# A change to a kernel

A Trainium2 kernel in Tile. Each change is traced through the code before it is run; then its result is given, and at the end why.

## The inputs

From the reference program:

~~~python
D_MODEL = 1024
BATCH = 1
SEQ = 256
DEPTH = 2
N_HEADS = 16
HEAD_DIM = D_MODEL // N_HEADS
MOBA_BLOCK = 256
MOBA_TOPK = 3
Q_CHUNK = 32
ROPE_THETA = 10000.0
RWKV_HEAD = 64
RWKV_HEADS = D_MODEL // RWKV_HEAD
DECAY_LORA = 64
AAA_LORA = 64
GATE_LORA = 128
LNX_EPS = 64e-5
D_FF = ((8 * D_MODEL // 3 + 127) // 128) * 128
CONV_WIDTH = 3
N_MIXERS = 2
N_ATTN_LAYERS = (DEPTH + N_MIXERS - 1) // N_MIXERS
N_RWKV_LAYERS = DEPTH // N_MIXERS
RMS_EPS = 1e-6
kernel_name = 'moba_rwkv7_convffn_hybrid'
_first_inputs = setup_inputs
_narrow_inputs = setup_inputs
~~~

The reference program's inputs, by name, type and shape:

~~~text
x: float32 [1, 256, 1024]
norm_mix: float32 [2, 1024]
norm_ffn: float32 [2, 1024]
norm_final: float32 [1024]
attn_w_qkv: float32 [1, 1024, 3072]
attn_w_o: float32 [1, 1024, 1024]
rwkv_mu: float32 [1, 6, 1024]
rwkv_w_rkv: float32 [1, 3, 1024, 1024]
rwkv_w0: float32 [1, 1024]
rwkv_w1: float32 [1, 1024, 64]
rwkv_w2: float32 [1, 64, 1024]
rwkv_a0: float32 [1, 1024]
rwkv_a1: float32 [1, 1024, 64]
rwkv_a2: float32 [1, 64, 1024]
rwkv_g1: float32 [1, 1024, 128]
rwkv_g2: float32 [1, 128, 1024]
rwkv_k_k: float32 [1, 1024]
rwkv_k_a: float32 [1, 1024]
rwkv_r_k: float32 [1, 16, 64]
rwkv_lnx_w: float32 [1, 1024]
rwkv_lnx_b: float32 [1, 1024]
rwkv_w_o: float32 [1, 1024, 1024]
ffn_w_gate: float32 [2, 1024, 2816]
ffn_w_up: float32 [2, 1024, 2816]
ffn_conv_w: float32 [2, 3, 2816]
ffn_conv_b: float32 [2, 2816]
ffn_w_down: float32 [2, 2816, 1024]
~~~

## The kernel

This version passes the check below. Parts that the changes do not touch are left out, as marked.

~~~python
import math
from contextlib import ExitStack, nullcontext
from itertools import chain
import concourse.bass as bass
import concourse.tile as tile
from concourse import mybir
F32 = mybir.dt.float32
F32R = mybir.dt.float32r
I32 = mybir.dt.int32
AF = mybir.ActivationFunctionType
OP = mybir.AluOpType
AX = mybir.AxisListType.X
S, D, H, N, FF = 256, 1024, 16, 64, 2816
KT, FT, C = D // 128, FF // 128, 128
NB = 17
RMS_EPS, LNX_EPS = 1e-6, 64e-5
DEC = math.exp(-0.5)
NEG = -1e30
VEC = {}
_o = 0
for _n, _w in (("mix0", 8), ("mix1", 8), ("ffn0", 8), ("ffn1", 8), ("final", 8), ("mu", 48), ("w0", 8), ("a0", 8),
               ("k_k", 8), ("k_a", 8), ("r_k", 8), ("lnx_w", 8), ("lnx_b", 8), ("cw0", 66), ("cw1", 66),
# ... lines 23 to 25 left out
NVEC = _o
CON = {}
# ... lines 28 to 32 left out
NCON = _o
class Ring:
    def __init__(self, tl, n, width):
        self.tl, self.n, self.w, self.i = tl, n, width, 0
    def next(self):
        i = self.i % self.n
        self.i += 1
        return self.tl[:, i * self.w:(i + 1) * self.w]
def weave(gens, *others):
    gens, others, live = list(gens), list(others), []
    while gens or live or others:
        if gens:
            live.append(gens.pop(0))
        for group in (live, others):
            for g in list(group):
                try:
                    next(g)
                except StopIteration:
                    group.remove(g)
class Trunk:
    def __init__(self, ctx, tc, a):
        self.tc, self.nc, self.a = tc, tc.nc, a
        nc = self.nc
        pool = lambda n, b, **k: ctx.enter_context(tc.tile_pool(name=n, bufs=b, **k))
        self.cst = pool("cst", 1)
        self.rawp = pool("rawp", 4)
        self.wp = pool("wp", 4)
        self.bp = pool("bp", NB)
        self.wk = pool("wk", 2)
        self.psum = pool("psum", 4, space=bass.MemoryType.PSUM)
        self.h = self.cst.tile([128, KT, S], F32, name="h")
        self.con = self.cst.tile([128, NCON], F32, name="con")
        self.vec = self.cst.tile([128, NVEC], F32, name="vec")
        self.eps = self.cst.tile([128, 3], F32, name="eps")
        nc.vector.memset(self.eps[:, 0:1], RMS_EPS)
        nc.vector.memset(self.eps[:, 1:2], LNX_EPS)
    def table(self, func, after):
        self.nc.scalar.activation(self.eps[:, 2:3], after[:, 0:1], func, scale=0.0)
    def b(self, shape, dt=F32, name="b"):
        return self.bp.tile(shape, dt, name=name, tag="b")
    def acc(self, shape):
        return self.psum.tile(shape, F32, name="acc", tag="acc")
    def pt(self, shape):
        return self.psum.tile(shape, F32, name="pt", tag="pt", bufs=2)
    def pu(self, shape):
        return self.psum.tile(shape, F32, name="pu", tag="pu", bufs=2)
    def t1(self, name="t1"):
        return self.wk.tile([128, S], F32, name=name, tag="t1", bufs=4)
    def t2(self, name="t2"):
        return self.wk.tile([128, 2, S], F32, name=name, tag="t2", bufs=3)
    def v(self, name, i):
        o = VEC[name] + i
        return self.vec[:, o:o + 1]
    def c(self, name, lo=0, n=128):
        o = CON[name] + lo
        return self.con[:, o:o + n]
    def raw(self):
        return self.rawp.tile([128, 1024], F32, name="raw")
    def pieces(self, dram, n, own=0, after=False, fine=0):
        for i in range(n):
            raw = self.raw()
            t = (self.b if i >= n - own else self.wp.tile)([128, 2, 1024], F32R, name="whl")
            w = 512 if i < fine else 1024
            for o in range(0, 1024, w):
                r = raw[:, o:o + w]
                with self.tc.issue_after(self.dma.ins) if after else nullcontext():
                    self.dma = self.nc.sync.dma_start(r, dram[i // 2][:, i % 2 * 1024 + o:i % 2 * 1024 + o + w])
                self.split_act(t[:, 0, o:o + w], t[:, 1, o:o + w], r)
            yield t[:, 0], t[:, 1]
    def split_act(self, hi, lo, src):
        return self.nc.scalar.copy(hi, src), self.nc.vector.tensor_sub(lo, src, hi.bitcast(F32))
    def mm3(self, out, lh, ll, rh, rl, start, stop):
        mm = self.nc.tensor.matmul
        mm(out, lhsT=lh, rhs=rh, start=start, stop=False, skip_group_check=True)
        mm(out, lhsT=lh, rhs=rl, start=False, stop=False, skip_group_check=True)
        mm(out, lhsT=ll, rhs=rh, start=False, stop=stop, skip_group_check=True)
    def begin(self, gname, split=True, tok=False):
        self.g, self.tok = gname, tok
        self.ss = self.wk.tile([128, S], F32, name="ss")
        self.xhi = self.xlo = None
        if split:
            self.xhi = self.b([128, KT, S], F32R, "xhi")
            self.xlo = self.b([128, KT, S], F32R, "xlo")
        self.hg = self.b([128, KT, S], name="hg") if gname == "final" else None
    def finish(self, kt):
        nc, h = self.nc, self.h[:, kt]
        if self.xhi is not None:
            g = self.v(self.g, kt)
            nc.scalar.activation(self.xhi[:, kt], h, AF.Identity, scale=g)
            nc.vector.scalar_tensor_tensor(self.xlo[:, kt], h, g, self.xhi[:, kt].bitcast(F32),
                                           op0=OP.mult, op1=OP.subtract)
        if kt == 0:
            nc.scalar.activation(self.ss, h, AF.Square)
        elif kt < 7 or self.tok:
            sq = self.t1("sq")
            nc.scalar.activation(sq, h, AF.Square)
            nc.vector.tensor_add(self.ss, self.ss, sq)
        else:
            self.s7 = self.wk.tile([128, S], F32, name="s7", bufs=1)
            nc.scalar.activation(self.s7, h, AF.Square)
        if self.hg is not None:
            nc.scalar.activation(self.hg[:, kt], h, AF.Copy, scale=self.v(self.g, kt))
    def rstd_tok(self):
        nc = self.nc
        ps = self.pt([128, 2])
        part = [self.ss] if self.tok else [self.ss, self.s7]
        for t in range(2):
            for i, z in enumerate(part):
                nc.tensor.matmul(ps[:, t:t + 1], lhsT=z[:, t * 128:t * 128 + 128], rhs=self.c("mean", 0, 1),
                                 start=t == i == 0, stop=i == len(part) - 1, skip_group_check=True)
        r = self.wk.tile([128, 2], F32, name="rtok")
        nc.scalar.activation(r, ps, AF.Sqrt, bias=self.eps[:, 0:1])
        nc.vector.reciprocal(r, r)
        return r
    def rstd(self):
        r = self.rstd_tok()
        ps = self.pt([128, S])
        for t in range(2):
            self.nc.tensor.transpose(ps[:, t * 128:t * 128 + 128], r[:, t:t + 1].to_broadcast([128, 128]),
                                     self.c("ident"))
        return ps
    def out_proj(self, w, gname, split=True):
        nc = self.nc
        ps = []
        late = []
        for kt in range(KT):
            z = yield
# ... lines 160 to 186 left out
        for lo, n in ((0, 1), (1, 1), (2, 2), (4, 2), (6, 2)):
# ... lines 188 to 193 left out
    def attention(self, nxt="ffn0"):
        nc = self.nc
        xhi, xlo = self.xhi, self.xlo
        V = self.b([128, 2, D], name="V")
# ... lines 198 to 204 left out
        def unit(g, t):
# ... lines 206 to 217 left out
            if rt is None:
                rt = self.rstd_tok()
                self.table(AF.Exp, rt)
                cs = self.wk.tile([128, 2, 2, 64], F32, name="cs", bufs=1)
# ... lines 222 to 247 left out
        def soft(j):
# ... lines 249 to 258 left out
            st = self.wk.tile([128, 4, 2, 2], F32, name="st", bufs=4)
# ... lines 260 to 278 left out
            if j == H // 2 - 1:
                self.table(AF.Sqrt, p[:, 1])
        def mix(kt):
            po = self.pu([128, S])
            for e in range(2):
                hd, o = 2 * kt + e, slice(64 * e, 64 * e + 64)
                vv = slice(hd * 64, hd * 64 + 64)
                p = ptb[hd // 5][:, hd % 5]
                nc.tensor.matmul(po[o], lhsT=V[:, 0, vv], rhs=p[:, :256], start=True, stop=False,
                                 skip_group_check=True)
                nc.tensor.matmul(po[o, 128:], lhsT=V[:, 1, vv], rhs=p[:, 256:], start=False, stop=True,
                                 skip_group_check=True)
            self.split_act(oh[:, kt], ol[:, kt], po)
            return oh[:, kt], ol[:, kt]
        units = chain.from_iterable(unit(g, t) for g, t in ((1, 0), (1, 1), (0, 2), (1, 2)))
        for _ in chain(unit(0, 0), unit(0, 1)):
            pass
        z = []
        def early():
            for _ in range(13):
                yield
            for kt in range(4):
                z.append(mix(kt))
                yield
        oh = self.b([128, KT, S], F32R, "oh")
        ol = self.b([128, KT, S], F32R, "ol")
        weave(chain.from_iterable((soft(j), iter(())) for j in range(H // 2)), units, early())
        wo = self.out_proj(self.pieces(self.a["wo0"], KT, own=4), nxt)
        next(wo)
        for kt in range(KT):
            if kt >= 4:
                z.append(mix(kt))
            wo.send(z[kt])
    def ffn(self, l, nxt, split=True, ahead=iter(())):
        nc = self.nc
        xhi, xlo = self.xhi, self.xlo
        rs = self.wk.tile([128, S], F32, name="rs", bufs=1)
        nc.scalar.copy(rs, self.rstd())
        gb = self.b([128, 3, 2, S + 2], name="gb")
        nc.gpsimd.memset(gb[:, :, :, 0:2], 0.0)
        tmp = Ring(self.b([128, 2048], name="ftmp"), 8, 256)
        hh = [(self.b([128, 8, S], F32R, "hh"), self.b([128, 8, S], F32R, "hl")) for _ in range(3)]
        w = self.pieces(self.a[f"wgu{l}"], 2 * FT)
        for f in range(FT):
            ps = self.acc([128, 2, S])
            for u in range(2):
                hi, lo = next(w)
                for kt in range(KT):
                    k = slice(kt * 128, kt * 128 + 128)
                    self.mm3(ps[:, u], hi[:, k], lo[:, k], xhi[:, kt], xlo[:, kt], kt == 0, kt == 7)
            g = gb[:, f % 3]
            nc.vector.tensor_mul(g[:, :, 2:], ps, rs[:, None, :].to_broadcast([128, 2, S]))
            cw = lambda i: self.v(f"cw{l}", f * 3 + i)
            t = tmp.next()
            nc.scalar.activation(t, g[:, 0, 2:], AF.Identity, scale=cw(2), bias=self.v(f"cb{l}", f))
            nc.vector.scalar_tensor_tensor(t, g[:, 0, 1:S + 1], cw(1), t, op0=OP.mult, op1=OP.add)
            nc.vector.scalar_tensor_tensor(t, g[:, 0, 0:S], cw(0), t, op0=OP.mult, op1=OP.add)
            nc.scalar.activation(t, t, AF.Silu)
            nc.vector.tensor_mul(t, t, g[:, 1, 2:])
            self.split_act(hh[f // 8][0][:, f % 8], hh[f // 8][1][:, f % 8], t)
        self.table(AF.Sqrt, t)
        self.begin(nxt, split)
        w = self.pieces(self.a[f"wd{l}"], FT)
        blk = 0
        for fo in range(KT):
            ps = self.acc([128, S])
            for f in range(FT):
                if blk % 8 == 0:
                    hi, lo = next(w)
                    if blk >= 56 and blk % 16 == 8:
                        next(ahead, None)
                k = slice(blk % 8 * 128, blk % 8 * 128 + 128)
                blk += 1
                self.mm3(ps, hi[:, k], lo[:, k], hh[f // 8][0][:, f % 8], hh[f // 8][1][:, f % 8],
                         f == 0, f == FT - 1)
            nc.vector.tensor_add(self.h[:, fo], self.h[:, fo], ps)
            self.finish(fo)
    def keys_ahead(self):
        for w in self.pieces(self.a["wk"], KT, own=KT, after=True):
            self.ahead.append(w)
            yield
    def rwkv(self, nxt="ffn1"):
        nc, a, tc = self.nc, self.a, self.tc
        mm = nc.tensor.matmul
        ident, sel = self.c("ident"), self.c("sel", 0, 2)
        headr = self.wk.tile([128, 128], F32R, name="headr", bufs=1)
        nc.gpsimd.tensor_copy(headr, self.c("head"))
        wk = self.ahead
        l1 = self.b([128, 2, KT, 128], name="l1")
        nc.sync.dma_start(l1[:, 0], a["w1a1"])
        nc.sync.dma_start(l1[:, 1], a["g1"])
        l1m = self.b([128, KT, 128], name="l1m")
        for o, n in ((0, 1), (64, 4)):
            m = self.vec[:, VEC["mu"] + n * 8:VEC["mu"] + n * 8 + 8, None]
            nc.vector.tensor_mul(l1m[:, :, o:o + 64], l1[:, 0, :, o:o + 64], m.to_broadcast([128, KT, 64]))
        omk = self.wk.tile([128, KT], F32, name="omk", bufs=1)
        nc.vector.tensor_scalar(omk, self.vec[:, VEC["k_a"]:VEC["k_a"] + KT], -1.0, 1.0, op0=OP.mult, op1=OP.add)
        rs = self.rstd()
        self.table(AF.Sigmoid, rs)
        xn = self.b([128, KT, S + 1], name="xn")
        nc.gpsimd.memset(xn[:, :, 0:1], 0.0)
        xx = self.b([128, KT, S], name="xx")
        def mix(dst, n, kt):
            return nc.vector.scalar_tensor_tensor(dst, xx[:, kt], self.v("mu", n * 8 + kt), xn[:, kt, 1:],
                                                  op0=OP.mult, op1=OP.add)
        def hilo():
            return self.b([128, KT, S], F32R, "mhi"), self.b([128, KT, S], F32R, "mlo")
        def mix2(x, n, kt):
            t = self.t1("mx")
            return mix(t, n, kt), *self.split_act(x[0][:, kt], x[1][:, kt], t)
        pwa, pg = self.pt([128, S]), self.pu([128, S])
        def lora(kt):
            nc.vector.scalar_tensor_tensor(xn[:, kt, 1:], self.h[:, kt], self.v("mix1", kt), rs,
                                           op0=OP.mult, op1=OP.mult)
            nc.vector.tensor_sub(xx[:, kt], xn[:, kt, :S], xn[:, kt, 1:])
            mm(pwa, lhsT=l1[:, 0, kt], rhs=xn[:, kt, 1:], start=kt == 0, stop=False)
            t = self.t1("mx")
            mix(t, 5, kt)
            mm(pwa, lhsT=l1m[:, kt], rhs=xx[:, kt], start=False, stop=kt == 7)
            mm(pg, lhsT=l1[:, 1, kt], rhs=t, start=kt == 0, stop=kt == 7)
        xk = hilo()
        pk = []
        def key(fo, kts):
            f = slice(fo * 128, fo * 128 + 128)
            for kt in kts:
                self.mm3(pk[fo // 2][:, fo % 2], wk[kt][0][:, f], wk[kt][1][:, f], xk[0][:, kt], xk[1][:, kt],
                         kt == 0 and fo % 2 == 0, kt == 7)
        KK = self.b([128, KT, S], name="KK")
        A = self.b([128, KT, S], name="A")
        cm = self.b([128, KT, 2, C + 1], name="cm")
        nc.gpsimd.memset(cm[:, :, :, 0:1], 0.0)
        KE = self.b([128, KT, S], name="KE")
        E2 = self.b([128, KT, 2, C], name="E2")
        E1, E2f = cm, E2.rearrange("p k c t -> p k (c t)")
        Bh, Kt, Kh = A, KK, KE
        xv = hilo()
        l2 = self.b([128, 2, D], name="l2")
        nc.sync.dma_start(l2[:, 0], a["w2a2"])
        nc.sync.dma_start(l2[:, 1], a["g2"])
        lt = self.wk.tile([128, S], F32, name="lt", bufs=1)
        gt = self.wk.tile([128, S], F32, name="gt", bufs=1)
        mid = self.wk.tile([128, KT, 2], F32, name="mid", bufs=1)
        fac = self.wk.tile([128, KT], F32, name="fac", bufs=1)
        two = [slice(2 * p, 2 * p + 2) for p in range(4)]
        def rates(p):
            pw, pa = self.pt([128, 2, S]), self.pu([128, 2, S])
            for e in range(2):
                f = slice((2 * p + e) * 128, (2 * p + e) * 128 + 128)
                mm(pw[:, e], lhsT=l2[:64, 0, f], rhs=lt[:64], start=True, stop=True)
                mm(pa[:, e], lhsT=l2[64:, 0, f], rhs=lt[64:], start=True, stop=True)
            sg = [self.t1("sg") for _ in range(2)]
            for e in range(2):
                fo = 2 * p + e
                nc.scalar.activation(sg[e], pw[:, e], AF.Sigmoid, bias=self.v("w0", fo))
                nc.scalar.activation(A[:, fo], pa[:, e], AF.Sigmoid, bias=self.v("a0", fo))
            return sg
        def decays(p, sg):
            j = two[p]
            for e in range(2):
                fo = 2 * p + e
                for c in range(2):
                    nc.vector.tensor_tensor_scan(cm[:, fo, c, 1:], self.c("ones"), sg[e][:, c * C:c * C + C], 0.0,
                                                 op0=OP.mult, op1=OP.add)
                nc.scalar.activation(KE[:, fo], A[:, fo], AF.Identity, scale=self.v("k_a", fo),
                                     bias=omk[:, fo:fo + 1])
            nc.vector.tensor_copy(mid[:, j], cm[:, j, :, C // 2])
            nc.vector.tensor_sub(cm[:, j], cm[:, j], mid[:, j, :, None].to_broadcast([128, 2, 2, C + 1]))
            nc.vector.tensor_add(fac[:, j], cm[:, j, 0, C], mid[:, j, 1])
        def powers(p):
            j = two[p]
            nc.scalar.activation(E2[:, j], cm[:, j, :, 1:], AF.Exp, scale=DEC)
            nc.scalar.activation(cm[:, j], cm[:, j], AF.Exp, scale=-DEC)
        def rated(p):
            nc.vector.tensor_mul(A[:, two[p]], A[:, two[p]], E2f[:, two[p]])
        def sums(dst, x):
            for e in range(2):
                for tt in range(2):
                    mm(dst[:, tt, 2 * e:2 * e + 2], lhsT=x[:, e, tt * 128:tt * 128 + 128], rhs=sel,
                       start=True, stop=True, skip_group_check=True)
        def spread(ps, r):
            for e in range(4):
                for tt in range(2):
                    mm(ps[e % 2 * 64:e % 2 * 64 + 64, e // 2, tt * 128:tt * 128 + 128],
                       lhsT=r[:, tt, e:e + 1].to_broadcast([128, 64]), rhs=ident, start=True, stop=True,
                       skip_group_check=True)
        sqs, rns = {}, {}
        def square_keys(p):
            nc.scalar.copy(KK[:, two[p]], pk[p])
            sqs[p] = self.t2("sq")
            for e in range(2):
                fo = 2 * p + e
                nc.scalar.activation(sqs[p][:, e], KK[:, fo], AF.Square, scale=self.v("k_k", fo))
        def key_norms(p):
            pn = self.pt([128, 2, 4])
            sums(pn, sqs[p])
            rns[p] = self.wk.tile([128, 2, 4], F32, name="rn")
            nc.scalar.activation(rns[p], pn, AF.Sqrt)
        def rates_of_keys(p):
            nc.vector.tensor_mul(KE[:, two[p]], KE[:, two[p]], KK[:, two[p]])
        def inverse_norms(p):
            nc.vector.tensor_scalar(rns[p], rns[p], 1e-12, None, op0=OP.max)
            nc.vector.reciprocal(rns[p], rns[p])
        def directions(p):
            j = two[p]
            ps = self.pu([128, 2, S])
            spread(ps, rns[p])
            for e in range(2):
                fo = 2 * p + e
                nc.vector.scalar_tensor_tensor(KK[:, fo], KK[:, fo], self.v("k_k", fo), ps[:, e],
                                               op0=OP.mult, op1=OP.mult)
            nc.vector.tensor_mul(A[:, j], A[:, j], KK[:, j])
            kk = KK[:, j].rearrange("p k (c t) -> p k c t", c=2)
            nc.vector.tensor_mul(kk, kk, E1[:, j, :, :C])
        def prod(dst, mask, x, y, q, new):
            ps = [n([128, 4, 128]) for n in new]
            for i in range(4):
                j, t = 2 * q + i // 2, slice(i % 2 * C, i % 2 * C + C)
                for e in range(2):
                    o = slice(64 * e, 64 * e + 64)
                    mm(ps[e][:, i], lhsT=x[o, j, t], rhs=y[o, j, t], start=True, stop=True)
            for e in range(2):
                if mask is None:
                    nc.scalar.copy(dst[e], ps[e])
                else:
                    m = self.c(mask).bitcast(I32)[:, None, :].to_broadcast([128, 4, 128])
                    nc.vector.copy_predicated(dst[e], m, ps[e])
        def at(k, c):
            return k // 4 * 8 + k % 2 * 4 + k // 2 % 2 * 2 + c
        def four(x, q):
            return [x[q // 2][:, i:i + 4] for i in (q % 2 * 8, q % 2 * 8 + 4)]
        def square(zero=True):
            t = [self.b([128, 16, 128], name="sqr") for _ in range(2)]
            if zero:
                for z in t:
                    nc.gpsimd.memset(z, 0.0)
            return t
        TT = square(False)
        VB = self.b([128, 2, D], name="VB")
        vps = {}
        def values(i):
            w, kp = i // 4, i % 4
            if kp == 0:
                vps[w] = [self.acc([128, 512]) for _ in range(2)]
            hi, lo = wvs[i]
            for k2 in range(2):
                kt = 2 * kp + k2
                f = slice(k2 * 512, k2 * 512 + 512)
                for tt in range(2):
                    x = slice(tt * 128, tt * 128 + 128)
                    self.mm3(vps[w][tt], xv[0][:, kt, x], xv[1][:, kt, x], hi[:, f], lo[:, f], kt == 0, kt == 7)
            if kp == 3:
                for tt in range(2):
                    nc.scalar.copy(VB[:, tt, w * 512:w * 512 + 512], vps[w][tt])
        def half(kt):
            if kt == 0:
                pk.extend(self.acc([128, 2, S]) for _ in range(4))
            for fo in range(KT):
                key(fo, (kt,))
        wv, wvs = self.pieces(a["wv"], KT), []
        rest = range(4, KT)
        def order():
            for kt in range(7):
                lora(kt)
            mix2(xk, 2, 0)
            lora(7)
            half(0)
            nc.scalar.activation(lt[:64], pwa[:64], AF.Tanh)
            nc.scalar.copy(lt[64:], pwa[64:])
            nc.scalar.activation(gt, pg, AF.Sigmoid)
            mix2(xk, 2, 1)
            s0 = rates(0)
            half(1)
            mix2(xk, 2, 2)
            decays(0, s0)
            s1 = rates(1)
            half(2)
            mix2(xk, 2, 3)
            decays(1, s1)
            s2 = rates(2)
            half(3)
            mix2(xk, 2, 4)
            mix2(xk, 2, 5)
            mix2(xk, 2, 6)
            mix2(xk, 2, 7)
            decays(2, s2)
            s3 = rates(3)
            decays(3, s3)
            self.table(AF.Exp, A[:, 7])
            for p in range(4):
                powers(p)
            nc.scalar.activation(fac, fac, AF.Exp, scale=-DEC)
            self.table(AF.Sqrt, fac)
            for kt in range(4):
                mix2(xv, 3, kt)
            wvs.append(next(wv))
            for p in range(4):
                rated(p)
            key(0, rest)
            key(1, rest)
            square_keys(0)
            key(2, rest)
            mix2(xv, 3, 4)
            rates_of_keys(0)
            key_norms(0)
            mix2(xv, 3, 5)
            inverse_norms(0)
            key(3, rest)
            square_keys(1)
            directions(0)
            key(4, rest)
            rates_of_keys(1)
            key_norms(1)
            mix2(xv, 3, 6)
            inverse_norms(1)
            prod(four(TT, 0), None, Bh, Kt, 0, (self.pt, self.pu))
            key(5, rest)
            square_keys(2)
            directions(1)
            key(6, rest)
            rates_of_keys(2)
            key_norms(2)
            mix2(xv, 3, 7)
            inverse_norms(2)
            prod(four(TT, 1), None, Bh, Kt, 1, (self.pt, self.pu))
            key(7, rest)
            square_keys(3)
            directions(2)
            wvs.append(next(wv))
            values(0)
            rates_of_keys(3)
            key_norms(3)
            inverse_norms(3)
            prod(four(TT, 2), None, Bh, Kt, 2, (self.pt, self.pu))
            directions(3)
            wvs.append(next(wv))
            values(1)
            wvs.append(next(wv))
            prod(four(TT, 3), None, Bh, Kt, 3, (self.pt, self.pu))
        with tc.manual_schedule(engines={mybir.EngineType.PE, mybir.EngineType.DVE, mybir.EngineType.Activation}):
            order()
        G = self.b([128, KT, S], name="G")
        for p in range(4):
            ps = self.pu([128, 2, S])
            for e in range(2):
                fo = 2 * p + e
                mm(ps[:, e], lhsT=l2[:, 1, fo * 128:fo * 128 + 128], rhs=gt, start=True, stop=True)
            nc.scalar.copy(G[:, 2 * p:2 * p + 2], ps)
        for i in range(2, KT):
            if i > 3:
                wvs.append(next(wv))
            values(i)
        xr = self.b([128, KT, S], name="xr")
        for kt in range(KT):
            mix(xr[:, kt], 0, kt)
        GX = self.b([128, 2, 32, 32], name="GX")
        tm = self.wp.tile([128, 2, 1024], F32, name="whl")[:, 0]
        X = GX[:, 1]
        nc.gpsimd.memset(X, 0.0)
        nc.gpsimd.memset(X.rearrange("p a b -> p (a b)")[:, 0:1024:33], 1.0)
        tg = tm.rearrange("p (a b) -> p a b", b=32)
        for q in range(4):
            r = slice(32 * q, 32 * q + 32)
            nc.scalar.copy(tg[r, :, :16], TT[0][r, :, r].rearrange("p h t -> p t h"))
            nc.vector.tensor_copy(tg[r, :, 16:], TT[1][r, :, r].rearrange("p h t -> p t h"))
        nc.vector.transpose(GX[:, 0], tg)
        for j in range(31):
            n, m = 31 - j, j + 1
            t = tm[:, :n * m].rearrange("p (a b) -> p a b", b=m)
            nc.vector.tensor_mul(t, GX[:, 0, j + 1:, j:j + 1].to_broadcast([128, n, m]),
                                 X[:, j:j + 1, :m].to_broadcast([128, n, m]))
            last = nc.vector.tensor_sub(X[:, j + 1:, :m], X[:, j + 1:, :m], t)
        Rt = self.b([128, KT, 2, C], name="Rt")
        Rtf = Rt.rearrange("p k c t -> p k (c t)")
        nc.gpsimd.memset(Rt[:, :, :, 0:1], 0.0)
        def state():
            PN = self.b([128, 32, 64], name="PN")
            nc.gpsimd.memset(PN, 0.0)
            DT = square()
            for r, o in ((slice(0, 96), 0), (slice(32, 64), 32)):
# ... lines 658 to 660 left out
            for q in range(4):
                r = slice(32 * q, 32 * q + 32)
                nc.scalar.copy(DT[0][r, :, r].rearrange("p h t -> p t h"), td[r, :, :16])
                nc.vector.tensor_copy(DT[1][r, :, r].rearrange("p h t -> p t h"), td[r, :, 16:])
            def corner32(i):
                z = self.pt([128, 16, 32])
                zs = self.t2("zs").rearrange("p a (b c) -> p (a b) c", c=32)
                for hc in range(16):
                    for b0 in (0, 64):
                        r0, r1 = slice(b0, b0 + 32), slice(b0 + 32, b0 + 64)
                        mm(z[r1, hc], lhsT=TT[i][r0, hc, r1], rhs=PN[r0, 16 * i + hc, :32], start=True, stop=True,
                           skip_group_check=True)
                for b0 in (0, 64):
                    r1 = slice(b0 + 32, b0 + 64)
                    nc.scalar.copy(zs[r1], z[r1])
                yield
                q = self.pu([128, 16, 32])
                for hc in range(16):
                    for b0 in (0, 64):
# ... lines 680 to 688 left out
            def corner64(g):
                i, g8 = g // 2, g % 2 * 8
                z = self.pt([128, 8, 64])
                zs = self.t2("zs").rearrange("p a (b c) -> p (a b) c", c=64)
                for k in range(8):
# ... lines 694 to 703 left out
            V = self.b([128, 2, D], name="V")
            for tt in range(2):
                for w in range(2):
                    f = slice(w * 512, w * 512 + 512)
                    v = VB[:, tt, f].rearrange("p (h v) -> p h v", v=64)
                    m = self.wk.tile([128, 8], F32, name="vm")
# ... lines 710 to 718 left out
            XS = self.b([128, 2, D], name="XS")
            def mv(q):
                m = [mt.next().rearrange("p (a b) -> p a b", a=4) for _ in range(2)]
                prod(m, "lt", Kh, Kt, q, (self.pt, self.pu))
                yield
                ps = self.pt([128, 2, 4, 64])
                for k in range(4):
                    hs = slice((4 * q + k) * 64, (4 * q + k) * 64 + 64)
                    for c in range(2):
                        mm(ps[:, c, k], lhsT=m[k % 2][:, k // 2 * 2 + c], rhs=V[:, c, hs], start=True, stop=True)
                nc.scalar.copy(XS[:, :, 256 * q:256 * q + 256], ps.rearrange("p c e v -> p c (e v)"))
            weave(mv(q) for q in range(4))
            BK = self.b([128, 2, D], name="BK")
# ... lines 732 to 737 left out
            U = XS
            S1 = self.wk.tile([128, 8, 64], F32, name="S1", bufs=1)
            def solve(c, q):
                ps = self.pt([128, 8, 64])
                for k in range(8):
                    hd = 8 * q + k
                    mm(ps[:, k], lhsT=DT[q][:, at(k, c)], rhs=XS[:, c, hd * 64:hd * 64 + 64], start=True, stop=True)
                nc.scalar.mul(U[:, c, q * 512:q * 512 + 512], ps.rearrange("p a b -> p (a b)"), -1.0)
# ... lines 746 to 778 left out
            RK = square()
            for q in range(4):
                prod(four(RK, q), "le", Kh, Rtf, q, (self.acc, self.acc))
            VT = self.b([128, KT, S], name="VT")
            bon = VT
            for p in range(4):
                j = slice(2 * p, 2 * p + 2)
                ps = self.acc([128, 2, S])
                for e in range(2):
                    fo = 2 * p + e
                    for tt in range(2):
                        nc.tensor.transpose(ps[:, e, tt * 128:tt * 128 + 128], VB[:, tt, fo * 128:fo * 128 + 128], ident)
                nc.scalar.copy(VT[:, j], ps)
                t = self.t2("rk")
                for e in range(2):
# ... lines 794 to 796 left out
                th, tl = (self.wk.tile([128, 2, S], F32R, name=n, tag="t2", bufs=3) for n in ("rkh", "rkl"))
                self.split_act(th, tl, t)
                ps = self.acc([128, 2, S])
                mm(ps, lhsT=headr, rhs=th, start=True, stop=False)
                mm(ps, lhsT=headr, rhs=tl, start=False, stop=True)
                nc.vector.tensor_mul(bon[:, j], VT[:, j], ps)
                for fo in (2 * p, 2 * p + 1):
# ... lines 804 to 806 left out
            RB = square()
            for q in range(4):
                prod(four(RB, q), "le", Bh, Rtf, q, (self.acc, self.acc))
            py = [self.acc([128, 2, S]) for _ in range(4)]
            def outs(b):
                for jj in range(2):
                    for c in range(2):
                        for e in range(2):
                            j = 2 * b + jj
                            hd = 2 * j + e
                            yield (j, c, slice(64 * e, 64 * e + 64), slice(hd * 64, hd * 64 + 64), at(hd % 8, c),
                                   py[b][64 * e:64 * e + 64, jj, c * C:c * C + C], jj == c == 0)
            for b in range(4):
                for j, c, o, hs, i, y, first in outs(b):
                    mm(y, lhsT=V[:, c, hs], rhs=RK[b // 2][:, i], start=first, stop=False, skip_group_check=True)
            for b in range(4):
                for j, c, o, hs, i, y, first in outs(b):
                    if c:
                        mm(y, lhsT=S1[o, j], rhs=Rtf[o, j, C:], start=False, stop=False, skip_group_check=True)
            wo = self.out_proj(self.pieces(a["wo1"], KT, own=4), nxt)
            next(wo)
            YC = self.b([128, KT, S], name="YC")
            zh, zl = self.b([128, KT, S], F32R, "zh"), self.b([128, KT, S], F32R, "zl")
            def norm(b):
                for j, c, o, hs, i, y, _ in outs(b):
                    mm(y, lhsT=U[:, c, hs], rhs=RB[b // 2][:, i], start=False, stop=True, skip_group_check=True)
                j = slice(2 * b, 2 * b + 2)
                y = YC[:, j]
                sq = self.t2("sq")
                nc.scalar.activation(sq, py[b], AF.Square)
                nc.scalar.copy(y, py[b])
                yield
                pv = self.pt([128, 2, 4])
                sums(pv, sq)
                rn = self.wk.tile([128, 2, 4], F32, name="rn4")
                nc.scalar.activation(rn, pv, AF.Sqrt, scale=1.0 / N, bias=self.eps[:, 1:2])
                nc.vector.reciprocal(rn, rn)
                yield
                ps = self.pu([128, 2, S])
                spread(ps, rn)
                nc.vector.tensor_mul(y, y, ps)
                nc.vector.tensor_mul(y, y, G[:, j])
                nc.vector.tensor_add(y, y, bon[:, j])
                self.split_act(zh[:, j], zl[:, j], y)
            weave(norm(b) for b in range(4))
            for j in range(8):
                wo.send((zh[:, j], zl[:, j]))
        with tc.issue_after(last.ins):
            state()
    def final(self):
        nc = self.nc
        rs = self.rstd()
        for lo, n in ((0, 2), (2, 2), (4, 2), (6, 1), (7, 1)):
            o = self.hg[:, lo:lo + n]
            nc.vector.tensor_mul(o, o, rs[:, None, :].to_broadcast([128, n, S]))
            nc.sync.dma_start(self.a["out"][:, lo:lo + n], o)
def trunk(tc, a):
    with ExitStack() as ctx:
        t = Trunk(ctx, tc, a)
        t.start()
        t.attention()
        t.ahead = []
        t.ffn(0, "mix1", split=False, ahead=t.keys_ahead())
        t.rwkv()
        t.ffn(1, "final", split=False)
        t.final()
def pack(x, norm_mix, norm_ffn, norm_final, attn_w_qkv, attn_w_o, rwkv_mu, rwkv_w_rkv, rwkv_w0, rwkv_w1, rwkv_w2,
# ... lines 874 to 876 left out
    A = np.asarray
    ca = lambda z: np.ascontiguousarray(z)
    col = lambda z: A(z).reshape(-1, 128).T
    kp = lambda w: A(w).reshape(-1, 128, A(w).shape[-1]).transpose(1, 0, 2)
    out = {"x": ca(A(x)[0].T.reshape(KT, 128, S).transpose(1, 0, 2))}
    def stationary(w):
        n = A(w).shape[1] // 128
        return A(w).reshape(-1, 128, n, 128).transpose(2, 1, 0, 3)
    def stream(w):
        t = stationary(w)
        return ca(t.reshape(-1, 2, 128, 1024).transpose(0, 2, 1, 3).reshape(-1, 128, 2048))
    def moving(w):
        n = A(w).shape[1] // 512
        return ca(A(w).reshape(2, 4, 128, n, 512).transpose(3, 0, 2, 1, 4).reshape(2 * n, 128, 2048))
    wq = moving(A(attn_w_qkv)[0]).reshape(3, 2, 2, 128, 2048)
    out["wqkv"] = ca(np.stack([wq[t, g] for t, g in ((0, 0), (1, 0), (0, 1), (1, 1), (2, 0), (2, 1))])
# ... lines 893 to 895 left out
    rkv = A(rwkv_w_rkv)[0]
    out["wr"], out["wk"], out["wv"] = stream(rkv[0]), rows(rkv[1]), moving(rkv[2])
    for l in range(2):
        gu = np.stack([stationary(A(ffn_w_gate)[l]), stationary(A(ffn_w_up)[l])], 2)
        out[f"wgu{l}"] = ca(gu.reshape(FT, 128, 2048))
        d = stationary(A(ffn_w_down)[l]).transpose(1, 0, 2, 3).reshape(128, FT // 2, 2048)
        out[f"wd{l}"] = ca(d.transpose(1, 0, 2))
    out["w1a1"] = ca(np.concatenate([kp(A(rwkv_w1)[0]), kp(A(rwkv_a1)[0])], 2))
    out["g1"] = ca(kp(A(rwkv_g1)[0]))
    out["w2a2"] = ca(np.concatenate([A(rwkv_w2)[0], A(rwkv_a2)[0]], 0))
    out["g2"] = ca(A(rwkv_g2)[0])
# ... lines 907 to 913 left out
    i = np.arange(128)
    head = (i[:, None] // 64 == i[None] // 64).astype(f)
    ident = np.eye(128, dtype=f)
    sel = (i[:, None] // 64 == np.arange(2)[None]).astype(f)
# ... lines 918 to 926 left out
def kernel(**inputs):
# ... lines 928 to 932 left out
    a = {n: nc.dram_tensor(n, z.shape, mybir.dt.from_np(z.dtype), kind="ExternalInput").ap()
         for n, z in arrays.items()}
    a["out"] = nc.dram_tensor("out", (128, KT, S), F32, kind="ExternalOutput").ap()
# ... lines 936 to 941 left out
~~~

## The check

Each version is built for the chip and then run in the instruction-level simulator with its race detector on. The run must end, and the outputs must be finite and agree with the reference within bounds. A version can fail by a data race, a semaphore race, a deadlock, NaN or inf, wrong values, a read of memory that it has not written, or a refusal by the build. The simulator fills memory that was never written with NaN and refuses most reads of bytes that still belong to an earlier tile. Tile gives a tile its slot at its first write; tiles of one tag take their slots in the order in which the code first writes them, while other ready work may be reordered; a deadlock over slots is found when the kernel is built.

## Change 1, to the kernel above

~~~diff
--- before.py
+++ after.py
@@ -77,7 +77,7 @@
     def pu(self, shape):
         return self.psum.tile(shape, F32, name="pu", tag="pu", bufs=2)
     def t1(self, name="t1"):
-        return self.wk.tile([128, S], F32, name=name, tag="t1", bufs=4)
+        return self.wk.tile([128, S], F32, name=name, tag="t1", bufs=6)
     def t2(self, name="t2"):
         return self.wk.tile([128, 2, S], F32, name=name, tag="t2", bufs=3)
     def v(self, name, i):
@@ -88,10 +88,10 @@
         return self.con[:, o:o + n]
     def raw(self):
         return self.rawp.tile([128, 1024], F32, name="raw")
-    def pieces(self, dram, n, own=0, after=False, fine=0):
+    def pieces(self, dram, n, own=0, lead=0, after=False, fine=0):
         for i in range(n):
             raw = self.raw()
-            t = (self.b if i >= n - own else self.wp.tile)([128, 2, 1024], F32R, name="whl")
+            t = (self.b if i >= n - own or i < lead else self.wp.tile)([128, 2, 1024], F32R, name="whl")
             w = 512 if i < fine else 1024
             for o in range(0, 1024, w):
                 r = raw[:, o:o + w]
@@ -345,7 +345,7 @@
             for f in range(FT):
                 if blk % 8 == 0:
                     hi, lo = next(w)
-                    if blk >= 56 and blk % 16 == 8:
+                    if blk % 16 == 8 and blk >= 16:
                         next(ahead, None)
                 k = slice(blk % 8 * 128, blk % 8 * 128 + 128)
                 blk += 1
@@ -354,8 +354,12 @@
             nc.vector.tensor_add(self.h[:, fo], self.h[:, fo], ps)
             self.finish(fo)
     def keys_ahead(self):
+        self.wvs, self.wv = [], self.pieces(self.a["wv"], KT, lead=2, after=True)
         for w in self.pieces(self.a["wk"], KT, own=KT, after=True):
             self.ahead.append(w)
+            yield
+        for _ in range(2):
+            self.wvs.append(next(self.wv))
             yield
     def rwkv(self, nxt="ffn1"):
         nc, a, tc = self.nc, self.a, self.tc
@@ -515,18 +519,19 @@
         TT = square(False)
         VB = self.b([128, 2, D], name="VB")
         vps = {}
-        def values(i):
+        def values(i, h):
             w, kp = i // 4, i % 4
-            if kp == 0:
+            if kp == 0 and h == 0:
                 vps[w] = [self.acc([128, 512]) for _ in range(2)]
+            while len(wvs) <= i:
+                wvs.append(next(wv))
             hi, lo = wvs[i]
-            for k2 in range(2):
-                kt = 2 * kp + k2
-                f = slice(k2 * 512, k2 * 512 + 512)
-                for tt in range(2):
-                    x = slice(tt * 128, tt * 128 + 128)
-                    self.mm3(vps[w][tt], xv[0][:, kt, x], xv[1][:, kt, x], hi[:, f], lo[:, f], kt == 0, kt == 7)
-            if kp == 3:
+            kt = 2 * kp + h
+            f = slice(h * 512, h * 512 + 512)
+            for tt in range(2):
+                x = slice(tt * 128, tt * 128 + 128)
+                self.mm3(vps[w][tt], xv[0][:, kt, x], xv[1][:, kt, x], hi[:, f], lo[:, f], kt == 0, kt == 7)
+            if kt == 7:
                 for tt in range(2):
                     nc.scalar.copy(VB[:, tt, w * 512:w * 512 + 512], vps[w][tt])
         def half(kt):
@@ -534,85 +539,100 @@
                 pk.extend(self.acc([128, 2, S]) for _ in range(4))
             for fo in range(KT):
                 key(fo, (kt,))
-        wv, wvs = self.pieces(a["wv"], KT), []
+        pend = []
+        def mix_a(x, n, kt):
+            t = self.t1("mx")
+            mix(t, n, kt)
+            nc.scalar.copy(x[0][:, kt], t)
+            pend.append((x, kt, t))
+        def mix_b():
+            x, kt, t = pend.pop(0)
+            nc.vector.tensor_sub(x[1][:, kt], t, x[0][:, kt].bitcast(F32))
+        def mixes(x, n, kts):
+            for kt in kts:
+                mix_a(x, n, kt)
+                while len(pend) > 1:
+                    mix_b()
+        wv, wvs = self.wv, self.wvs
         rest = range(4, KT)
         def order():
             for kt in range(7):
                 lora(kt)
-            mix2(xk, 2, 0)
+                if kt == 5:
+                    mix_a(xk, 2, 0)
+            mix_b()
             lora(7)
-            half(0)
             nc.scalar.activation(lt[:64], pwa[:64], AF.Tanh)
             nc.scalar.copy(lt[64:], pwa[64:])
             nc.scalar.activation(gt, pg, AF.Sigmoid)
-            mix2(xk, 2, 1)
+            half(0)
+            mixes(xk, 2, (1, 2, 3, 4))
             s0 = rates(0)
+            s1 = rates(1)
             half(1)
-            mix2(xk, 2, 2)
+            mixes(xk, 2, (5,))
             decays(0, s0)
-            s1 = rates(1)
+            mixes(xk, 2, (6,))
+            decays(1, s1)
+            mixes(xk, 2, (7,))
+            mix_b()
+            s2 = rates(2)
+            s3 = rates(3)
             half(2)
-            mix2(xk, 2, 3)
-            decays(1, s1)
-            s2 = rates(2)
             half(3)
-            mix2(xk, 2, 4)
-            mix2(xk, 2, 5)
-            mix2(xk, 2, 6)
-            mix2(xk, 2, 7)
             decays(2, s2)
-            s3 = rates(3)
             decays(3, s3)
             self.table(AF.Exp, A[:, 7])
             for p in range(4):
                 powers(p)
             nc.scalar.activation(fac, fac, AF.Exp, scale=-DEC)
             self.table(AF.Sqrt, fac)
-            for kt in range(4):
-                mix2(xv, 3, kt)
-            wvs.append(next(wv))
-            for p in range(4):
-                rated(p)
             key(0, rest)
             key(1, rest)
             square_keys(0)
+            rated(0)
+            mixes(xv, 3, (0, 1))
+            rates_of_keys(0)
             key(2, rest)
-            mix2(xv, 3, 4)
-            rates_of_keys(0)
-            key_norms(0)
-            mix2(xv, 3, 5)
-            inverse_norms(0)
             key(3, rest)
             square_keys(1)
+            key_norms(0)
+            rated(1)
+            inverse_norms(0)
+            key(4, rest)
             directions(0)
-            key(4, rest)
+            key(5, rest)
+            square_keys(2)
             rates_of_keys(1)
             key_norms(1)
-            mix2(xv, 3, 6)
             inverse_norms(1)
-            prod(four(TT, 0), None, Bh, Kt, 0, (self.pt, self.pu))
-            key(5, rest)
-            square_keys(2)
+            key(6, rest)
+            mixes(xv, 3, (2,))
             directions(1)
-            key(6, rest)
-            rates_of_keys(2)
-            key_norms(2)
-            mix2(xv, 3, 7)
-            inverse_norms(2)
-            prod(four(TT, 1), None, Bh, Kt, 1, (self.pt, self.pu))
             key(7, rest)
             square_keys(3)
+            rates_of_keys(2)
+            rated(2)
+            key_norms(2)
+            inverse_norms(2)
+            mixes(xv, 3, (3,))
+            mix_b()
+            prod(four(TT, 0), None, Bh, Kt, 0, (self.pt, self.pu))
+            values(0, 0)
             directions(2)
-            wvs.append(next(wv))
-            values(0)
             rates_of_keys(3)
+            rated(3)
             key_norms(3)
             inverse_norms(3)
+            mixes(xv, 3, (4,))
+            prod(four(TT, 1), None, Bh, Kt, 1, (self.pt, self.pu))
+            values(0, 1)
+            directions(3)
+            mixes(xv, 3, (5,))
             prod(four(TT, 2), None, Bh, Kt, 2, (self.pt, self.pu))
-            directions(3)
-            wvs.append(next(wv))
-            values(1)
-            wvs.append(next(wv))
+            values(1, 0)
+            mixes(xv, 3, (6, 7))
+            mix_b()
             prod(four(TT, 3), None, Bh, Kt, 3, (self.pt, self.pu))
         with tc.manual_schedule(engines={mybir.EngineType.PE, mybir.EngineType.DVE, mybir.EngineType.Activation}):
             order()
@@ -623,10 +643,8 @@
                 fo = 2 * p + e
                 mm(ps[:, e], lhsT=l2[:, 1, fo * 128:fo * 128 + 128], rhs=gt, start=True, stop=True)
             nc.scalar.copy(G[:, 2 * p:2 * p + 2], ps)
-        for i in range(2, KT):
-            if i > 3:
-                wvs.append(next(wv))
-            values(i)
+        for i in range(3, 2 * KT):
+            values(i // 2, i % 2)
         xr = self.b([128, KT, S], name="xr")
         for kt in range(KT):
             mix(xr[:, kt], 0, kt)
~~~

### Trace

1. Hunks in order.
- `t1`: tag "t1" goes from 4 to 6 slots, +2 KiB per partition.
- `pieces`: with `lead`, pieces `i < lead` come from tag "b" (17 slots) instead of `wp`.
- `ffn`: `next(ahead)` fires at `blk % 16 == 8 and blk >= 16`.
- `keys_ahead`: after eight wk pieces, two wv pieces are loaded into "b" slots.
- `values(i, h)`: one kt per call, pieces fetched on demand; touches `vps` (tag "acc"), `xv`, `VB`.
- `mix_a`, `mix_b`, `mixes`: the lo half of `mix2` is deferred through `pend`.
- `order`: re-sequenced; final loop runs `values` for i = 3..15.

2. Prefetch trips. `blk` runs 0..175. The condition holds at 24, 40, 56, 72, 88, 104, 120, 136, 152, 168: ten trips. Eight yield wk pieces (24..136), and two yield wv pieces 0 and 1 (152, 168). `self.wvs` holds two entries before `rwkv`. In `ffn(1)` the iterator is empty.

3. Do the "b" slots suffice in the down phase of `ffn(0)`? Tiles held:
- `hh`: 6. All three pairs are read for every `fo`; the pair `hh[2]` is read at f = 21 of fo = 7.
- `xhi`, `xlo`, `gb`, `ftmp`: last read in the gate/up phase, so released.
- `begin("mix1", False)`: no `xhi`, no `hg`.
- wk 8, wv 2.

The total is 16 of 17. The wv tiles take free slots without waiting on `hh`.

4. Do they suffice in `order`, where PE, DVE and Activation follow the written order? First writes in code order: `l1`, `l1m`, `xn`, `cm` (memset), `l2`. The `hh` tiles free once `ffn(0)` ends, which needs nothing from `rwkv`. Held at that point: wk 8 + wv 2 + 5 = 15.
- `lora(0)` writes `xx`: 16.
- `mix_a(xk, 2, 0)` at kt = 5 writes `xk[0]` through `nc.scalar.copy`: 17.
- `mix_b()` writes `x[1][:, kt]`, the first write of `xk[1]`: the 18th tile.

5. Check of the count against `NB = 17` in the passing code. There, at `mix2(xk, 2, 0)` before `lora(7)`, the held tiles are wk 8, `l1`, `l1m`, `xn`, `cm`, `l2`, `xx`, and both `xk`: 16. After `lora(7)`, `l1` and `l1m` free (14). `A`, `KE`, `E2` make 17, and `l2` is still needed by the `G` matmuls. The first `mix2(xv, 3, 0)` then needs two more slots while nothing listed has freed: wk is read by `key(.., rest)`, `xk` likewise. That gives 19 and disagrees with the passing code, so the count needs correcting.

6. Correction. The release follows the last access of each tile. `half(kt)` reads `wk[kt]` for all eight fo, and `rest = range(4, KT)` reads only `wk[4..7]`. So `wk[0]`..`wk[3]` free after `half(0)`..`half(3)`. The passing code at `mix2(xv)` holds wk 4, `xn`, `xx`, `cm`, `l2`, `xk` 2, `A`, `KE`, `E2` = 13, plus 2 = 15, then `KK` 16 and `TT[0]` 17, with `xn`/`xx` kept for `xr`. `TT[1]` is written by `prod(.., 2)`, after `key(7, rest)` frees wk and `xk`. `VB` comes at `values(3)`. The passing code fits in 17, so the counting method stands. The count of step 4 is taken before any `half`, so the correction does not lower it.

7. Which tile can free a slot for `xk[1]` at `mix_b()` in the new order?
- wk[0]: last read in `half(0)`, whose `mm3` reads `xk[1][:, 0]` as `rl`. It needs the blocked write.
- wk[1..7], wv 0 and 1: read later still, by matmuls that need `xk` or follow on PE.
- `xn`, `xx`, `cm`, `l2`: read much later.
- `l1`, `l1m`: last read in `lora(7)`: `mm(pwa, lhsT=l1m[:, kt], rhs=xx[:, kt], ...)` and `mm(pg, lhsT=l1[:, 1, kt], rhs=t, ...)`. These need `xn[:, 7]`, `xx[:, 7]` and `t`, written by DVE instructions of `lora(7)`.

The text is `mix_b()` then `lora(7)`. Both are DVE work, inside `tc.manual_schedule` with DVE among the engines. The Trainium skill, page "PSUM — Partial Sum Buffer", states that the VectorE queue is strict FIFO. The `tensor_sub` of `mix_b` waits for a slot, the slot waits on PE reads in `lora(7)`, and those wait on DVE instructions queued behind that `tensor_sub`. The cycle closes.

8. Could `cm` or `l2` take slots later and leave room? Their first writes, `nc.gpsimd.memset(cm[:, :, :, 0:1], 0.0)` and `nc.sync.dma_start(l2[:, 0], ...)`, stand before `order()`. Tiles of one tag are first written in code order, so both hold slots before `xx`. `KK`, `A`, `KE`, `E2`, `xv`, `TT` (`square(False)`) and `VB` are unwritten and hold none. Recount at `mix_b()`: 8 + 2 + `l1`, `l1m`, `xn`, `cm`, `l2`, `xx`, `xk[0]` = 17 held, one more requested. `start`, `attention` and `out_proj` are partly left out; any tile they kept would only raise the count.

9. `pend` queue. xk: `mix_a` 0, `mix_b` 0. `mixes(1..4)` leaves lo of 4 pending; lo 1..3 are written before `half(1)`. `mixes(5)`, `(6)`, `(7)` and `mix_b()` finish 4..7 before `key(0, rest)`. xv: lo 0 after (0, 1), lo 1 after (2), lo 2 and 3 before `values(0, 0)`. `values(0, 1)` reads kt 1 and `values(1, 0)` kt 2, both written. The last `mix_b()` finishes 7.

10. Tag "t1": `s0`, `s1` hold 4, one pending `mx`, and `mixes(5)` adds one: 6 slots, exactly met.

11. Tag "acc": `pk` holds 4, and `square_keys(0..3)` read all of them before `values(0, 0)` takes two. Indices: i = 3 gives `values(1, 1)`, kt 3; i = 7 gives kt 7, stop and copy for w = 0; i = 8 opens w = 1; i = 15 copies w = 1. Six wv pieces pass through four `wp` slots, each read before the next-but-four is written.

12. Data order: `rated(p)` follows `decays` and `powers` and precedes `directions(p)`. `rates_of_keys(p)` sits between `square_keys(p)` and `directions(p)` for p = 0..3. Each `prod(q)` follows `directions(q)`. The SBUF total cannot be formed from the printed lines; growth is 2 KiB.

13. Weighing. One fault is found and holds on every schedule that keeps the written DVE order: 18 "b" tiles are needed at `mix_b()` against 17 slots, with the freeing reads queued behind it. A space refusal from the extra 2 KiB is possible but unshown. The forecast is a slot deadlock reported when the kernel is built.

Verdict before the run: it deadlocks (chance of passing: 7 in 100).

### Result

The version deadlocked.

~~~text
DeadlockException: Deadlock detected!
Tile whl_4207 (needed by I-4209, InstTensorCopy from kernel.py::103) is waiting for a slot of tag 'whl' (without tag= or offset=, a tile's tag is its name) of pool 'wp' (bufs=4); all of that tag's slots are held by whl_4135, whl_4152, whl_4173, whl_4190.
Tile raw_4862 (needed by I-4863, InstDMACopy from kernel.py::790) is waiting for a slot of tag 'raw' (without tag= or offset=, a tile's tag is its name) of pool 'rawp' (bufs=4); all of that tag's slots are held by raw_4206, raw_4223, raw_4840, raw_4850.
Tile mlo_3495 (needed by I-3568, InstTensorTensor from kernel.py::550) is waiting for a slot of tag 'b' of pool 'bp' (bufs=17); all of that tag's slots are held by cm_3498, l1_3469, l1m_3472, l2_3504, mhi_3494, whl_2839, whl_2902, whl_2970, whl_3038, whl_3106, whl_3169, whl_3237, whl_3305, whl_3368, whl_3436, xn_3489, xx_3491.
If the tiles on a line above must be live at the same time, raise bufs= for their tag or give some of them another tag.
  line 954, in kernel: with tile.TileContext(nc) as tc:
~~~

## Trying a fix

Steps 4, 7 and 8 found it: `mlo_3495`, written by the `tensor_sub` at line 550, is the 18th "b" tile; the ten listed `whl` are eight wk pieces plus the two from `lead=2`. One lead piece must leave "b"; `wp` can hold it.

~~~diff
--- before.py
+++ after.py
@@ -355,5 +355,5 @@
             self.finish(fo)
     def keys_ahead(self):
-        self.wvs, self.wv = [], self.pieces(self.a["wv"], KT, lead=2, after=True)
+        self.wvs, self.wv = [], self.pieces(self.a["wv"], KT, lead=1, after=True)
         for w in self.pieces(self.a["wk"], KT, own=KT, after=True):
             self.ahead.append(w)
~~~

At `mix_b()` 9 pieces, 6 other tiles and both `xk` make 17. At the first `xv[1]` write: wk 4, wv 1, `xn`, `xx`, `cm`, `l2`, `xk` 2, `A`, `KE`, `E2`, `KK`, `xv` 2, again 17; `lead=2` would give 18 there too. Piece 1 is still fetched ahead, after the last wd piece, in `wp`. `TT` follows `key(7, rest)`. Both peaks are exact; the 2 KiB growth of "t1" remains the main risk, with left-out lines. Chance of passing: 83 in 100.

The patched version passed the check.

The run confirms that the patched version passes the check; it was not run on a chip. The patch cures the fault: eight wk pieces and one wv piece stay in "b", and piece 1 is still prefetched, in `wp`. It gives up one reserved "b" slot of the change and leaves no spare slot at the two counted peaks. The pass also settles the space risk at `bufs=6`. The 18 that `lead=2` would reach at `xv[1]` is a count, not run.

## Why change 1 failed

The rule comes from the message and the code: a tile of tag "b" takes one of `NB = 17` slots at its first write, and a write that waits on an engine whose order is pinned, as `tc.manual_schedule` pins it here, must not need a slot whose freeing reads depend on work queued behind it. Before the change the same first write also stood ahead of `lora(7)`, but no wv piece was in "b", so both `xk` halves made 16 tiles.

On a chip. The build stops while the instructions are being ordered, so no program exists and nothing reaches a chip.

The trace in hindsight. Step 7 decided it, on the count of step 4 and the recount of step 8. Step 5 is false in "nothing listed has freed: wk is read by `key(.., rest)`" and so in its counts of 17 and 19: `rest` reads only `wk[4..7]`, and `half(0)` to `half(3)` free the first four pieces. Step 6 corrects this, and its 17 at `TT[0]` holds. Step 8 took its count as a lower bound, since left-out lines could only add holders; the message shows that they held no "b" slot. The trace did not carry its count on to `xv[1]`, where the forecast of the try finds a second shortfall by the same rule. The 2 KiB space doubt of steps 12 and 13 is settled: the patched version keeps `bufs=6` and passes.

To carry over. When a prefetch moves tiles into a shared tag, list the tag's holders at each new first write inside a manually scheduled block, counting tiles opened early by a memset or DMA. Check that the reads which free a slot do not depend on instructions queued behind the waiting write on the same engine. Carry the count on past the first shortfall.
